# A change to a kernel

A Trainium2 kernel in raw Bass. Each change is traced through the code before it is run; then its result is given, and at the end why.

## The inputs

From the reference program:

~~~python
D_MODEL = 1024
BATCH = 1
SEQ = 512
DEPTH = 1
DEC_BATCH = 8
DEC_SEQ = 4
PAST_LEN = 4096
PAGE_SIZE = 128
HEAD_DIM = 64
Q_BLOCK = 128
NSA_HEADS = 8
NSA_KV_GROUPS = 2
NSA_HPG = NSA_HEADS // NSA_KV_GROUPS
CMP_LEN = 32
CMP_STRIDE = 16
CMP_HIDDEN = 2 * HEAD_DIM
SLC_LEN = 64
SLC_TOPN = 16
SLC_Q_BLOCK = 64
NSA_WIN = 512
FORCE_BONUS = 1.0e4
RWKV_HEADS = 8
RWKV_W = RWKV_HEADS * HEAD_DIM
R_DECAY = 64
R_ICLR = 64
R_GATE = 128
SHIFT_W = 3 * RWKV_W + R_DECAY + R_ICLR + R_GATE
GN_EPS = 64e-5
DIL_CONFIGS = ((128, 1), (512, 4), (2048, 16))
DIL_HPG = 4
DIL_HEADS = DIL_HPG * len(DIL_CONFIGS)
DIL_W = DIL_HEADS * HEAD_DIM
FF_HIDDEN = -(-8 * D_MODEL // (3 * 256)) * 256
NSA_Q = NSA_HEADS * HEAD_DIM
NSA_KV = 2 * NSA_KV_GROUPS * HEAD_DIM
NSA_GATE = 3 * NSA_HEADS
IN_SPLITS = (NSA_Q, NSA_KV, NSA_KV, NSA_KV, NSA_GATE, SHIFT_W, DIL_W, DIL_W, DIL_W, 3 * D_MODEL)
IN_W = sum(IN_SPLITS)
DEEPNORM_ALPHA = (2 * DEPTH) ** 0.25
DEEPNORM_BETA = (8 * DEPTH) ** -0.25
~~~

The reference program's inputs, by name, type and shape:

~~~text
x_prompt: float32 [1, 512, 1024]
x_sample: float32 [8, 4, 1024]
cache_nsa_cmp: float32 [1, 320, 2, 2, 128, 64]
cache_nsa_slc: float32 [1, 320, 2, 2, 128, 64]
cache_nsa_win: float32 [1, 8, 2, 2, 512, 64]
state_rwkv: float32 [1, 8, 8, 64, 64]
state_rwkv_shift: float32 [1, 8, 1, 1792]
cache_dil0: float32 [1, 8, 2, 4, 128, 64]
cache_dil1: float32 [1, 8, 2, 4, 512, 64]
cache_dil2: float32 [1, 8, 2, 4, 2048, 64]
page_table: int32 [8, 32]
c_prompt: float32 [1, 1024]
c_sample: float32 [8, 1024]
w_ada: float32 [1, 1024, 6144]
b_ada: float32 [1, 6144]
w_in: float32 [1, 1024, 8472]
phi_w1: float32 [1, 2, 32, 64, 128]
phi_pe: float32 [1, 2, 32, 64]
phi_w2: float32 [1, 2, 128, 64]
rw_mu: float32 [1, 1792]
rw_w0: float32 [1, 512]
rw_w2: float32 [1, 64, 512]
rw_a0: float32 [1, 512]
rw_a2: float32 [1, 64, 512]
rw_g2: float32 [1, 128, 512]
rw_kk: float32 [1, 512]
rw_ka: float32 [1, 512]
rw_rk: float32 [1, 8, 64]
rw_gn_g: float32 [1, 512]
rw_gn_b: float32 [1, 512]
w_br_a: float32 [1, 512, 1024]
w_br_b: float32 [1, 512, 1024]
w_br_c: float32 [1, 256, 1024]
w_o: float32 [1, 1024, 1024]
ln1_g: float32 [1, 1024]
ln1_b: float32 [1, 1024]
ln2_g: float32 [1, 1024]
ln2_b: float32 [1, 1024]
w_ffn1: float32 [1, 1024, 5632]
w_ffn2: float32 [1, 2816, 1024]
~~~

## The kernel

This version passes the check below. Parts that the changes do not touch are left out, as marked.

~~~python
import math
from contextlib import ExitStack
import numpy as np
import concourse.bass as bass
from concourse import mybir
P = 128
D = 1024
KD = D // P
SEQ = 512
DB, DT = 8, 4
NS = DB * DT
NT = SEQ + NS
HN = NT // 2
HD = 64
# ... lines 15 to 17 left out
GRP = 2
HPG = 4
# ... lines 20 to 24 left out
BIG = 1e30
DIL = ((128, 1), (512, 4), (2048, 16))
NC_P = (SEQ - 32) // 16 + 1
NC_S = (PAST + DT - 32) // 16 + 1
NBLK = PAST // 64 + 1
# ... lines 30 to 37 left out
AX = mybir.AxisListType.X
# ... lines 39 to 64 left out
def slopes(n):
    return [2.0 ** (-8.0 * (i + 1) / n) for i in range(n)]
class Chain:
    def __init__(self, eng, sem):
        self.eng, self.sem, self.n = eng, sem, 0
# ... lines 70 to 73 left out
def sem_maker(nc, ctx, phase):
# ... lines 75 to 78 left out
    def make(name):
        held.append(nc.alloc_semaphore(f"{phase}_{name}"))
# ... lines 81 to 84 left out
    return lambda name, shape, dt=F32: ctx.enter_context(nc.sbuf_tensor(f"{phase}_{name}", shape, dt))
def ps_maker(nc, ctx, phase):
    return lambda name, shape: ctx.enter_context(nc.psum_tensor(f"{phase}_{name}", shape, F32))
def conditioning(nc, a, m):
    with ExitStack() as ctx:
        sem, sb, ps = (f(nc, ctx, "ada") for f in (sem_maker, sb_maker, ps_maker))
# ... lines 91 to 95 left out
        wada = sb("wada", [P, 4, ADA_W])
# ... lines 97 to 185 left out
ADA_W = 2048
# ... lines 187 to 224 left out
    heads = [[next(p), i, p] for i, p in enumerate(programs)]
    while heads:
        first = min(heads, key=lambda x: (x[0], x[1]))
# ... lines 228 to 240 left out
        sem, sb, ps = (f(nc, ctx, "inp") for f in (sem_maker, sb_maker, ps_maker))
        self.nc, self.a, self.m = nc, a, m
        groups = [g for n in self.ORDER for g in GROUPS if TILE0[n] <= g[2] < TILE0[n] + TILES[n]]
        self.tiles = [(c + j * P, t0 + j, min(P, w - j * P)) for c, w, t0 in groups for j in range(-(-w // P))]
        of = lambda name: [n for n, x in enumerate(self.tiles) if 0 <= x[1] - TILE0[name] < TILES[name]]
# ... lines 246 to 250 left out
        self.wh, self.wl = sb("wh", [P, 2, KD, P], F32R), sb("wl", [P, 2, KD, P], F32R)
# ... lines 252 to 264 left out
        self.ch = sem("ch")
    def at(self, n, k=0.0):
# ... lines 267 to 300 left out
        elif n in self.gates:
# ... lines 302 to 317 left out
        ident, acc, o = self.m["ident"], self.acc, self.o
# ... lines 319 to 418 left out
    for g, (win, _) in enumerate(DIL):
# ... lines 420 to 432 left out
        for g, (win, _) in enumerate(DIL):
# ... lines 434 to 442 left out
    for name, w, heads, rows, cut in (("dil2", 2048, 8, 1, 28), ("dil1", 512, 8, 4, 4), ("win", 512, 4, 4, 4), ("dil0", 128, 8, 16, 1)):
# ... lines 444 to 451 left out
    first, last = 15, len(proj.tiles) - 2
# ... lines 453 to 463 left out
CH = 64
# ... lines 465 to 472 left out
class Mixer:
    def __init__(self, nc, a, m, ctx, proj):
        sem, sb, ps = (f(nc, ctx, "rw") for f in (sem_maker, sb_maker, ps_maker))
# ... lines 476 to 493 left out
        self.S = sb("S", [P, 4, HD])
# ... lines 495 to 502 left out
        self.B, self.C, self.D = ps("B", [P, 2, 512]), ps("C", [P, 2, 512]), ps("D", [P, 512])
        self.uses = 0
        self.pach, self.sach, self.nach = (sem(n) for n in ("pach", "sach", "nach"))
        self.consts, self.sht, self.ch, self.free = (sem(n) for n in ("consts", "sht", "ch", "free"))
        self.pbl, self.mixed, self.squashed, self.lora, self.lorad, self.squares, self.summed, self.rooted = (
            sem(n) for n in ("pbl", "mixed", "squashed", "lora", "lorad", "squares", "summed", "rooted"))
        self.bonused, self.bsum, self.cumd, self.exps, self.final, self.turned, self.tkept = (
            sem(n) for n in ("bonused", "bsum", "cumd", "exps", "final", "turned", "tkept"))
# ... lines 511 to 513 left out
        self.s0, self.x1, self.x1k, self.osp, self.ok, self.u, self.uk, self.sd, self.sk, self.od, self.oadd, self.cch = (
            sem(n) for n in ("s0", "x1", "x1k", "osp", "ok", "u", "uk", "sd", "sk", "od", "oadd", "cch"))
        self.mean, self.cen, self.var, self.std, self.gated, self.normed, self.nch, self.back, self.fin, self.fink = (
            sem(n) for n in ("mean", "cen", "var", "std", "gated", "normed", "nch", "back", "fin", "fink"))
    at = staticmethod(lambda h: (slice((h % 2) * 64, (h % 2) * 64 + 64), h // 2))
# ... lines 519 to 736 left out
    def chunk_tensor(self, pe):
        pos, at = self.pos, self.at
        half = (slice(0, CH), slice(CH, P))
# ... lines 740 to 836 left out
    def state_tensor(self, pe):
        pos, at, C, S = self.pos, self.at, self.C, self.S
# ... lines 839 to 889 left out
    def state_scalar(self, act):
        c = Chain(act, self.sach)
        nc, C = self.nc, self.C
# ... lines 893 to 907 left out
    def state_vector(self, dve):
        C, S = self.C, self.S
# ... lines 910 to 912 left out
        for c in range(NCH):
# ... lines 914 to 925 left out
            oc = self.m["obT"][:, :, c * CH:(c + 1) * CH]
# ... lines 927 to 992 left out
class SampleRecurrence:
    HR = HD // 2
    HH = HR // 2
    def __init__(self, nc, a, m, ot, sem, sb):
        self.a, self.out, self.ot = a, m["sample_state_out"], ot
        self.S = sb("sS", [P, self.HR, HD])
        self.tmp = sb("stmp", [P, self.HH, HD])[:, :, :]
        self.qs = sb("sq_", [P, DT, 6, HD])
        self.q = [self.qs[:, t] for t in range(DT)]
        self.vs = sb("vs", [P, DT, self.HR])
        self.sa = sb("sa", [P, self.HR])
        self.o = sb("o", [P, DT, self.HR])
        self.loaded, self.ch, self.done, self.back = (sem(s) for s in ("sloaded", "sch", "sdone", "sback"))
    def load(self, sp, part):
        st, HR = self.a["state_rwkv"][0].rearrange("b h i j -> (b h) i j"), self.HR
# ... lines 1008 to 1015 left out
    def vector(self, dve, start, pace):
# ... lines 1017 to 1020 left out
        for t in range(DT):
            r, d, k, kk, b = (self.q[t][:, j, :] for j in range(5))
            for i in range(2):
                at = start + pace * (2 * t + i)
                half = slice(i * self.HH, (i + 1) * self.HH)
# ... lines 1026 to 1060 left out
        sem, sb = (f(nc, ctx, "rws") for f in (sem_maker, sb_maker))
# ... lines 1062 to 1083 left out
class Compression:
    NSEQ = DB + 1
    NR = 6
    def __init__(self, nc, a, m, ctx):
        sem, sb, ps = (f(nc, ctx, "cmp") for f in (sem_maker, sb_maker, ps_maker))
# ... lines 1089 to 1101 left out
        self.per = sb("per", [32, P])
        self.peT = sb("peT", [P, 32])
        self.hc = sb("hc", [P, 2])
        first = sb("R", [P, 4, 2, 1024])
# ... lines 1106 to 1114 left out
        self.pT = ps("pT", [P, 4, 512])
# ... lines 1116 to 1151 left out
    def tensor(self, pe):
        m, pT, pH, pK, hid, w2 = self.m, self.pT, self.pH, self.pK, self.hid, self.w2
# ... lines 1154 to 1232 left out
    def scalar(self, act):
# ... lines 1234 to 1243 left out
        for w in range(len(self.steps)):
# ... lines 1245 to 1254 left out
            nc.scalar.activation(self.hid[:, w % 2, 0:nw], self.pH[:, w % 2, 0:nw], ACT.Gelu_apprx_tanh,
                                 bias=self.hc[:, c // 2:c // 2 + 1]).then_inc(self.act, 1)
    def vector(self, dve):
        m, pt = self.m, self.pt
        ch = Chain(dve, self.ix)
# ... lines 1260 to 1290 left out
                k = dve.tensor_copy(m["kcT"][gp, s, 0:NC_S], x[gp, 0:NC_S])
                if self.joint(i):
                    k = dve.tensor_copy(m["kcT"][gp, DB, 0:NC_P], x[gp, 257:257 + NC_P])
# ... lines 1294 to 1296 left out
                    k = dve.tensor_copy(m["vc"][0:n, s, h, gp], x[0:n, h * HD:(h + 1) * HD])
                if self.joint(i):
                    k = dve.tensor_copy(m["vc"][0:NC_P, DB, 0, gp], x[0:NC_P, 2 * HD:3 * HD])
# ... lines 1300 to 1313 left out
class Dilated:
    NK = 129
    PIECE = 43
    NB = 3
    def __init__(self, nc, a, m, ctx, cmp):
        sem, sb = (f(nc, ctx, "sdi") for f in (sem_maker, sb_maker))
# ... lines 1320 to 1322 left out
        self.qt = sb("qt", [NS, 768])
        self.q = sb("q", [P, 3, HD])
        self.bias = sb("bias", [P, 3, self.NK])
        self.s = sb("s", [P, 3, self.NK])
        self.st = sb("st", [P, 4, 3])
        self.tot = sb("tot", [P, 2])
        self.o = sb("o", [P, 3, 3, HD])
        self.oo = sb("oo", [P, HD])
        self.fl, self.qtr, self.qk, self.qst, self.loaded, self.sx, self.ex, self.ch, self.fin, self.ft, self.used = (
            sem(n) for n in ("fl", "qtr", "qk", "qst", "loaded", "sx", "ex", "ch", "fin", "ft", "used"))
        self.here = [sem(f"kv{i}") for i in range(self.NB)]
        keys = [[(g, 0, p) for p in range(3)] for g in range(3)]
# ... lines 1335 to 1363 left out
    def sync(self, sp):
# ... lines 1365 to 1367 left out
        sp.dma_start(self.bias[:, :, :], a["c_dbias"]).then_inc(self.loaded, 16)
        self.load(sp, 0)
        sp.wait_ge(self.qk, 2)
        sp.dma_start(a["QC"], self.qt[:, :]).then_inc(self.qst, 16)
# ... lines 1372 to 1374 left out
                         a["QC"].rearrange("q (g h d) -> q g h d", g=3, h=4)[:, :, h, :]).then_inc(self.loaded, 16)
        for i in range(1, len(self.order)):
            if i >= self.NB:
                sp.wait_ge(self.used, i - self.NB + 1)
# ... lines 1379 to 1384 stand in the diff
            sp.dma_start(x["qA"][g * HD:(g + 1) * HD, :, :],
                         a["PT"][t + g * 256:t + (g + 1) * 256, 0:SEQ].rearrange("(n d) t -> d n t", d=HD)).then_inc(m["queries_in"], 16)
        sp.dma_start(x["distc"], a["c_distc"].rearrange("n p k -> p n k")).then_inc(m["keys_in"], 16)
        sp.wait_ge(self.used, last + 1)
        for i, (name, col) in enumerate((("kvs", "slc"), ("kvw", "win"))):
            t = TILE0[name] * P
            sp.dma_start(x["kA"][:, i, :], a["PT"][t:t + P, 0:SEQ]).then_inc(m["keys_in"], 16)
            c = TM_COL[col] + P
            sp.dma_start(x["vA"][:, i, :, :], a["TM"][0:SEQ, c:c + P].rearrange("(k p) c -> p k c", p=P)).then_inc(m["keys_in"], 16)
        sp.wait_ge(self.used, last + 2)
        sp.dma_start(x["dist"], a["c_dist"].rearrange("n p k -> p n k")).then_inc(m["keys_in"], 16)
    def at(self, i, k):
        return 0.5 + 1.8 * i + k
    def tensor(self, pe):
# ... lines 1399 to 1408 left out
        pe.wait_ge(cmp.ok, len(cmp.steps))
        pe.transpose(cmp.pK[0:HD, 0, 0:P], self.oo[:, :], m["ident"][:, :]).then_inc(self.ft, 1)
    def scalar(self, act):
        nc, s, st = self.nc, self.s, self.st
        for g in range(3):
            yield self.at(self.order.index((g, 0, 2)), 1.7)
            act.wait_ge(self.sx, g + 1)
            nc.scalar.activation(s[:, g, :], s[:, g, :], ACT.Exp, bias=st[:, 0, g:g + 1], accum_out=st[:, 1, g:g + 1]).then_inc(self.ex, 1)
        yield self.at(len(self.order), -0.2)
        act.wait_ge(self.sx, 4)
# ... lines 1419 to 1426 stand in the diff
        c = Chain(dve, self.ch)
        yield -2
        dve.wait_ge(self.qtr, 1)
        dve.tensor_scalar(qt[:, 0:512], cmp.pH[0:NS, 1, :], HD ** -0.5, None, ALU.mult).then_inc(self.qk, 1)
        dve.tensor_scalar(qt[:, 512:768], cmp.pK[0:NS, 1, 0:256], HD ** -0.5, None, ALU.mult).then_inc(self.qk, 1)
        n = self.PIECE
        for i, (g, v, p) in enumerate(self.order):
            x = self.kv[:, i % self.NB]
            r = slice(p * n, (p + 1) * n)
# ... lines 1436 to 1439 left out
            if v == 0:
# ... lines 1441 to 1444 left out
                if p == 2:
                    yield self.at(i, 1.6)
                    c(dve.tensor_tensor(s[:, g, :], s[:, g, :], self.bias[:, g, :], ALU.add))
                    dve.tensor_reduce(st[:, 0, g:g + 1], s[:, g, :], AX, ALU.max, negate=True).then_inc(self.sx, 1)
            else:
                dve.wait_ge(self.ex, g + 1)
# ... lines 1451 to 1455 left out
        dve.tensor_reduce(tot[:, 0:1], st[:, 0, :], AX, ALU.min).then_inc(self.sx, 1)
# ... lines 1457 to 1459 left out
        dve.wait_ge(self.ex, 4)
# ... lines 1461 to 1466 left out
        dve.scalar_tensor_tensor(oo[:, :], o[:, 2, 0, :], st[:, 2, 2:3], oo[:, :], ALU.mult, ALU.add).then_inc(self.fin, 1)
# ... lines 1468 to 1471 left out
            dve.tensor_copy(m["ocT"][r, h // 2, SEQ:NT], cmp.pK[0:HD, 0, NS * h:NS * (h + 1)])
# ... lines 1473 to 1552 left out
def merge(nc, a, m):
    BR = (("w_br_a", "oaT", 4), ("w_br_b", "obT", 4), ("w_br_c", "ocT", 2))
    NB = 10
    with ExitStack() as ctx:
        sem, sb, ps = (f(nc, ctx, "mrg") for f in (sem_maker, sb_maker, ps_maker))
        w = sb("w", [P, 3, NB, P])
        wh, wl = sb("wh", [P, 2, NB, P], F32R), sb("wl", [P, 2, NB, P], F32R)
# ... lines 1560 to 1565 left out
        xloaded, xhigh, xlow, whigh, wlow, sig, done, used, ch, out, oused, merged = (
# ... lines 1567 to 1576 left out
        with nc.Block() as block:
# ... lines 1578 to 1610 left out
            def _(act):
                def weights(i):
                    act.wait_ge(loaded[i % 3], arrived(i))
                    if i >= 2:
                        act.wait_ge(done if i < KD + 2 else out, 3 * (i - 1) if i < KD + 2 else i - KD - 1)
                    nc.scalar.activation(wh[:, i % 2, 0:chunks(i)], w[:, i % 3, 0:chunks(i)], ACT.Copy).then_inc(whigh, 1)
# ... lines 1617 to 1662 left out
            def _(dve):
                c = Chain(dve, ch)
                def weights(i):
                    dve.wait_ge(whigh, i + 1)
                    split_low(dve, wl[:, i % 2, 0:chunks(i)], w[:, i % 3, 0:chunks(i)], wh[:, i % 2, 0:chunks(i)]).then_inc(wlow, 1)
# ... lines 1668 to 1706 left out
def feed_forward(nc, a, m):
# ... lines 1708 to 1712 left out
    with ExitStack() as ctx:
        sem, sb, ps = (f(nc, ctx, "ffn") for f in (sem_maker, sb_maker, ps_maker))
        fh, fl = sb("fh", [P, NF, NT], F32R), sb("fl", [P, NF, NT], F32R)
        w, wh, wl = m["fw"], m["fwh"], m["fwl"]
# ... lines 1717 to 1720 left out
        hsplit, whigh, wsplit, done, sd, used, used2, ch = (sem(s) for s in ("hsplit", "whigh", "wsplit", "done", "sd", "used", "used2", "ch"))
# ... lines 1722 to 1736 left out
        with nc.Block() as block:
# ... lines 1738 to 1791 left out
            def _(act):
                def shift(k):
# ... lines 1794 to 1799 left out
                    nc.scalar.activation(tmps[k % 3][:, 0:SEQ], m["xT"][:, k, 0:SEQ], ACT.Identity,
                                         bias=m["modT"][:, 3 * KD + k, 0:1], scale=m["modT"][:, 4 * KD + k, 0:1]).then_inc(shifted, 1)
# ... lines 1802 to 1805 left out
                def weights(i):
                    nk = PIECES[i][3]
                    act.wait_ge(loaded[i % 3], 16 * (i // 3))
                    act.wait_ge(done, i - 2)
                    nc.scalar.activation(wh[:, i % 3, 0:nk], w[:, i % 3, 0:nk], ACT.Copy).then_inc(whigh, 1)
# ... lines 1811 to 1836 left out
            def _(dve):
# ... lines 1838 to 1840 left out
                def scale(k):
# ... lines 1842 to 1862 left out
                def split(i):
                    nk = PIECES[i][3]
                    dve.wait_ge(whigh, i - 2)
                    split_low(dve, wl[:, i % 3, 0:nk], w[:, i % 3, 0:nk], wh[:, i % 3, 0:nk]).then_inc(wsplit, 1)
# ... lines 1867 to 1888 left out
                for j, (t, h) in enumerate(work):
                    if j % 2 == 0:
                        dve.wait_ge(turned, j + 1)
                        dve.tensor_copy(ys[j][0:rows(t), :], banks[0:rows(t), j % 8, :]).then_inc(kept[0], 1)
# ... lines 1893 to 1996 stand in the diff
                            pe.wait_ge(mread, 1)
                        pe.wait_ge(wl[l % 4], 16 * (l // 4 + 1))
                        modulation_step(pe, pM[:, :], m["cT"], wada[:, l % 4, :], l % KD).then_inc(mstep, 1)
                    if i in turn_at:
# ... lines 2001 to 2109 stand in the diff
                        dve.wait_ge(mturned, n + 1)
                        c(modulation_rows(dve, m, pM[:, :], (2 + 2 * n) * KD))
                        if n:
                            c(dve.tensor_scalar(m["modT"][:, 4 * KD:5 * KD, :], m["modT"][:, 4 * KD:5 * KD, :], 1.0, None, ALU.add))
# ... lines 2114 to 2131 stand in the diff
    HALVES = ((0, 33), (33, NBLK))
    with ExitStack() as ctx:
        sem, sb, ps = (f(nc, ctx, "sna") for f in (sem_maker, sb_maker, ps_maker))
        K = sb("K", [P, 6, 2048])
        V = sb("V", [P, 6, 2048])
        KT = sb("KT", [P, 8, 512])
        qd = sb("qd", [P, 2, HPG, NS])
        QD = sb("QD", [P, DB, 32])
        QX = sb("QX", [P, DB, 2, GRP, 32])
# ... lines 2141 to 2148 left out
        same = sb("same", [P, P])
# ... lines 2150 to 2152 left out
        score = sb("score", [P, 2, NBLK])
# ... lines 2154 to 2172 left out
        at = NBLK * NBLK + 33 * NBLK
# ... lines 2174 to 2178 left out
        pS = ps("pS", [P, 2, 512])
# ... lines 2180 to 2182 left out
        pO = ps("pO", [P, 512])
        lq_, lc, ln_, lt, lv, zero, built, kt, kk, su, sx, new, nadd = (sem(x) for x in (
# ... lines 2185 to 2188 left out
        mx, ex, tr, tk, pv, od, nt, nk, fin, ft, ch = (sem(x) for x in ("mx", "ex", "tr", "tk", "pv", "od", "nt", "nk", "fin", "ft", "ch"))
# ... lines 2190 to 2202 left out
        with nc.Block() as block:
# ... lines 2204 to 2234 left out
            def _(pool):
# ... lines 2236 to 2242 left out
                def keys(item):
                    if item in (4, 5):
                        pool.wait_ge(kt, 4 * (item - 3))
                    elif item >= 6:
                        pool.wait_ge(kt, last_turn(item - 6))
                    gather(K[:, slot_of(item)], 0, item, kg[slot_of(item)])
                def values(j):
                    dst, done, _ = value_home(j)
                    if j < 4:
                        pool.wait_ge(rk, 2)
                    elif j < 6:
                        pool.wait_ge(wpv, 2)
                    elif j < 8:
                        pool.wait_ge(kt, last_turn(j + 4))
                    elif j < 12:
                        pool.wait_ge(pv, 4)
                    elif j < 14:
                        pool.wait_ge(pv, 8)
                    else:
                        pool.wait_ge(kt, last_turn(j - 2))
                    gather(dst, 2, j, done)
# ... lines 2264 to 2283 left out
            def output(copy, i):
                f, g, n = i // 8, i // 4 % 2, i % 4
                r = slice((n % 2) * HD, (n % 2) * HD + HD)
                src = pK[g * HD:(g + 1) * HD, f, 0:P].rearrange("p (b g q n) -> p g n b q", b=4, g=2, q=DT)[:, g, n]
                copy(m["oaT"][r, 2 * g + n // 2, SEQ + 16 * f:SEQ + 16 * f + 16].rearrange("p (b q) -> p b q", q=DT), src)
            @block.tensor
            def _(pe):
                ident = m["ident"]
                def turn(k):
# ... lines 2293 to 2296 left out
                    else:
                        item = (k - 8) // 16 * 4 + b
# ... lines 2299 to 2315 left out
                def units():
# ... lines 2317 to 2392 left out
                def selected():
# ... lines 2394 to 2404 left out
                    def values(f, t):
                        n = 8 * f + t
                        pe.wait_ge(tk, n + 1)
                        if t == 0:
                            pe.wait_ge(wod if f == 0 else od, 2 if f == 0 else 1)
                        h, lq = t // 4, t % 4
                        homes = [value_home(8 * f + 4 * h + b) for b in range(4)]
                        for _, done, count in homes:
                            pe.wait_ge(done, count)
                        for j in range(4):
                            l = 4 * lq + 2 * (j % 2) + j // 2
                            for b in range(4):
                                v = homes[b][0].rearrange("p (g x) -> p g x", g=GRP)[:, :, l * HD:(l + 1) * HD]
                                i = pe.matmul(pO[32 * b:32 * b + 32, 256 + f * P:256 + (f + 1) * P], pp[:, n % 2, j * P + 32 * b:j * P + 32 * b + 32], v,
                                              start=(t == 0 and j == 0), stop=False)
                        i.then_inc(pv, 1)
# ... lines 2421 to 2444 left out
            def _(act):
                def units():
# ... lines 2447 to 2498 left out
            def _(dve):
                c = Chain(dve, ch)
                def first():
# ... lines 2502 to 2591 left out
                def selected():
                    late = []
                    for j in range(16):
# ... lines 2595 to 2601 left out
                        dve.sem_inc(sx, 1)
                def masked():
                    for f in range(2):
                        for w in range(8):
# ... lines 2606 to 2609 left out
                            dve.wait_ge(sx, 3 + 8 * f + w)
# ... lines 2611 to 2617 left out
                        dve.tensor_reduce(sst[:, f, 0:1], smax[:, f, :], AX, ALU.max, negate=True).then_inc(mx, 1)
                def last():
                    for f in range(2):
                        yield 72.5 if f == 0 else 96
                        dve.wait_ge(ex, 4 * f + 4)
# ... lines 2623 to 2628 left out
                weave(first(), window(), selected(), masked(), last())
                dve.wait_ge(ft, 1)
                for i in range(8):
                    output(dve.tensor_copy, i)
def build(nc, a):
    with ExitStack() as ctx:
        def sb(name, shape, dt=F32):
            return ctx.enter_context(nc.sbuf_tensor(name, shape, dt))
        m = {
            "ident": sb("ident", [P, P]), "headones": sb("headones", [P, P]),
# ... lines 2639 to 2644 stand in the diff
            m[name] = ctx.enter_context(nc.semaphore(name))
        with ExitStack() as mixer:
            m["obT"] = mixer.enter_context(nc.sbuf_tensor("obT", [P, 4, NT], F32))
            with ExitStack() as first:
                for name in ("hh", "hl"):
                    m[name] = first.enter_context(nc.sbuf_tensor(name, [P, KD, NT], F32R))
                for phase in FIRST:
                    phase(nc, a, m)
            for name, chunks in (("oaT", 4), ("ocT", 2)):
# ... lines 2654 to 2665 left out
            m["fw"] = mixer.enter_context(nc.sbuf_tensor("fw", [P, 3, KD, P], F32))
# ... lines 2667 to 2678 left out
def constants():
    c = {}
    c["ident"] = np.eye(P, dtype=np.float32)
    c["headones"] = np.kron(np.eye(2), np.ones((HD, HD))).astype(np.float32)
    c["reset"] = np.tile((np.arange(SEQ) % CH != 0).astype(np.float32), (P, 1))
    s, t = np.arange(P)[:, None] % CH, np.arange(CH)[None, :]
    mk = [((s // (2 * n) == t // (2 * n)) & (s // n % 2 == 0) & (t // n % 2 == 1)) for n in (1, 2, 4, 8, 16, 32)]
    mk += [s < t, s <= t, (s // 2 == t // 2) & (s % 2 == 1) & (t % 2 == 0), s == t]
    c["masks"] = np.stack(mk).astype(np.float32)
# ... lines 2688 to 2696 stand in the diff
    c["same"] = (r[:, None] // 4 == r[None, :] // 4).astype(np.float32)
    w, j = np.arange(2 * P)[:, None] * 16, np.arange(NBLK)[None, :] * 64
    c["ovl"] = ((w < j + 64) & (w + 31 >= j)).astype(np.float32)
    c["forced"] = np.tile(1e4 * np.isin(np.arange(NBLK), (0, NBLK - 2, NBLK - 1)), (P, 1)).astype(np.float32)
    c["tri"] = np.tril(np.ones((NBLK, NBLK)), -1).astype(np.float32)
    l = np.array([2 * lp + par for par in range(2) for lp in range(2)])
    x = np.concatenate([(4 * np.arange(P)[None, :] + l[:, None]).ravel(), 512 + np.arange(DT)])
    rel = 512 + q[:, None] - x[None, :]
    c["wbias"] = np.where((rel >= 0) & (rel <= 512), -slope[:, None] * rel, -BIG).astype(np.float32)
# ... lines 2706 to 2743 left out
    for i, (shape, name) in enumerate(_OUTS):
        args["o_" + name] = nc.dram_tensor(f"out_{i}_dram", shape, F32, kind="ExternalOutput").ap()
    for name, shape in _SCRATCH:
# ... lines 2747 to 2750 left out
~~~

## The check

Each version is built for the chip and then run in the instruction-level simulator with its race detector on. The run must end, and the outputs must be finite and agree with the reference within bounds. A version can fail by a data race, a semaphore race, a deadlock, NaN or inf, wrong values, a read of memory that it has not written, or a refusal by the build. The simulator fills memory that was never written with NaN and refuses most reads of bytes that still belong to an earlier tile.

## Change 1, to the kernel above

~~~diff
--- before.py
+++ after.py
@@ -1379,6 +1379,7 @@
             self.load(sp, i)
         last = len(self.order) - self.NB + 1
         x = prompt_tiles(m)
+        sp.dma_start(m["qscale"][:, :], a["c_qscale"]).then_inc(m["queries_in"], 16)
         sp.wait_ge(self.used, last)
         t = TILE0["qa"] * P
         for g in range(GRP):
@@ -1419,8 +1420,9 @@
         nc.scalar.activation(st[:, 3, :], st[:, 0, :], ACT.Exp, scale=-1.0, bias=self.tot[:, 0:1]).then_inc(self.ex, 1)
         yield 50
         qA = prompt_tiles(self.m)["qA"]
-        act.wait_ge(self.m["queries_in"], 32)
-        nc.scalar.activation(qA, qA, ACT.Copy, scale=HD ** -0.5).then_inc(self.m["queries_scaled"], 1)
+        act.wait_ge(self.m["queries_in"], 48)
+        for n in range(HPG):
+            nc.scalar.activation(qA[:, n, :], qA[:, n, :], ACT.Identity, scale=self.m["qscale"][:, n:n + 1]).then_inc(self.m["queries_scaled"], 1)
     def vector(self, dve):
         cmp, m = self.cmp, self.m
         q, qt, s, st, tot, o, oo = self.q, self.qt, self.s, self.st, self.tot, self.o, self.oo
@@ -1893,104 +1895,129 @@
 def prompt_attention(nc, a, m):
     SA = slopes(GRP * HPG)
     SC = slopes(12)
-    units = [(qt, "A", h) for qt in range(4) for h in range(8)] + [(qt, "C", h) for qt in range(4) for h in range(4)]
+    units = [(qt, "A", n) for qt in range(4) for n in range(HPG)] + [(qt, "C", n) for qt in range(4) for n in range(2)]
     NU = len(units)
-    mod_at = [4 + l for l in range(KD)] + [17 + l for l in range(KD)]
-    turn_at = [mod_at[KD - 1] + 3, mod_at[2 * KD - 1] + 3]
-    outs = [(31, 0, 4), (33, 4, 4), (35, 8, 4), (38, 12, 4), (46, 16, 4), (53, 20, 4)]
+    NA = 4 * HPG
+    mod_at = [2 + l for l in range(KD)] + [13 + l for l in range(KD)]
+    turn_at = [mod_at[KD - 1] + 2, mod_at[2 * KD - 1] + 2]
+    scale_at = 9
     with ExitStack() as ctx:
         sem, sb, ps = (f(nc, ctx, "pat") for f in (sem_maker, sb_maker, ps_maker))
         qC = sb("qC", [P, 6, SEQ])
         kC = sb("kC", [P, 6, SEQ])
         vC = sb("vC", [P, 4, 768])
         qA, kA, vA, dist, distc = (prompt_tiles(m)[n] for n in ("qA", "kA", "vA", "dist", "distc"))
-        s = sb("s", [P, 3, 3, SEQ])
-        pT = sb("pT", [P, 2, 3, SEQ])
-        st = sb("st", [P, 6, 4, 4])
-        tot = sb("tot", [P, 6, 2])
-        oc = sb("oc", [P, NU // 2, P])
+        s = sb("s", [P, 3, 3, 2, SEQ])
+        pT = sb("pT", [P, 3, 2, SEQ])
+        dg = sb("dg", [P, 2, 6, P])
+        st = sb("st", [P, 4, 4, 6])
+        tot = sb("tot", [P, 4, 2, 2])
         pS = ps("pS", [P, 3, 512])
         pX = ps("pX", [P, 2, 512])
         pO = ps("pO", [P, 2, 512])
         pM = ps("pM", [P, 512])
         wada = sb("wada", [P, 4, ADA_W])
         mm = sb("mm", [P, 2, 512])
-        qs, sc, sr, sx, sxt, ex, ee, tr, tk, pv, oe, ch = (
-            sem(n) for n in ("qs", "sc", "sr", "sx", "sxt", "ex", "ee", "tr", "tk", "pv", "oe", "ch"))
+        qs, sc, sr, sxt, ex, ee, diag, tr, tk, pv, oe, ch = (
+            sem(n) for n in ("qs", "sc", "sr", "sxt", "ex", "ee", "diag", "tr", "tk", "pv", "oe", "ch"))
         wl = [sem(f"wl{i}") for i in range(4)]
         mstep, mevac, mturned, mread = (sem(n) for n in ("mstep", "mevac", "mturned", "mread"))
-        loadedC, oturned, okept = sem("loadedC"), sem("oturned"), sem("okept")
+        loadedC = sem("loadedC")
         NLOADC = 16 * 3
-        def branch(u, b):
-            qt, kind, h = units[u]
+        def keys(u, b):
+            qt, kind, _ = units[u]
+            if kind == "A":
+                return (0, NC_P) if b == 0 else (0, (qt + 1) * P)
+            k0 = max(0, qt - 1) if b == 0 else 0
+            return k0, (qt + 1 - k0) * P
+        def head(u, j):
+            qt, kind, n = units[u]
+            return HPG * j + n if kind == "A" else 2 * n + j
+        def operands(u, b, j):
+            qt, kind, n = units[u]
             qc = slice(qt * P, (qt + 1) * P)
+            r = slice(j * HD, (j + 1) * HD)
+            k0, w = keys(u, b)
             if kind == "A":
-                g, n = h // HPG, h % HPG
-                r = slice(g * HD, (g + 1) * HD)
-                if b == 0:
-                    return qA[r, n, qc], m["kcT"][r, DB, 0:NC_P], 0, NC_P, [m["vc"][0:NC_P, DB, 0, r]], SA[h], distc[:, qt, 0:NC_P]
-                return (qA[r, n, qc], kA[r, b - 1, 0:(qt + 1) * P], 0, (qt + 1) * P,
-                        [vA[:, b - 1, k, r] for k in range(qt + 1)], SA[h], dist[:, 0, (3 - qt) * P:SEQ])
-            r = slice((h % 2) * HD, (h % 2) * HD + HD)
-            t = 2 * b + h // 2
-            k0 = max(0, qt - 1) if b == 0 else 0
-            c0 = (4 * b + h) * HD
-            return (qC[r, t, qc], kC[r, t, k0 * P:(qt + 1) * P], k0 * P, (qt + 1 - k0) * P,
-                    [vC[:, k, c0:c0 + HD] for k in range(k0, qt + 1)], SC[4 * b + h],
-                    dist[:, 1 + b, (3 - qt + k0) * P:SEQ])
-        others = lambda u: len([x for x in range(u) if units[x][1] == "C"])
+                return qA[r, n, qc], m["kcT"][r, DB, 0:NC_P] if b == 0 else kA[r, b - 1, 0:w]
+            return qC[r, 2 * b + n, qc], kC[r, 2 * b + n, k0 * P:k0 * P + w]
+        def bias(u, b, j):
+            qt, kind, n = units[u]
+            k0, w = keys(u, b)
+            if kind == "A":
+                return (distc[:, qt, 0:w] if b == 0 else dist[:, 0, (3 - qt) * P:SEQ]), SA[head(u, j)]
+            return dist[:, 1 + b, (3 - qt + k0) * P:SEQ], SC[4 * b + head(u, j)]
+        def value_tiles(u, b, j):
+            qt, kind, n = units[u]
+            k0, w = keys(u, b)
+            if kind == "A":
+                r = slice(j * HD, (j + 1) * HD)
+                return [m["vc"][0:NC_P, DB, 0, r]] if b == 0 else [vA[:, b - 1, k, r] for k in range(qt + 1)]
+            c = (4 * b + head(u, j)) * HD
+            return [vC[:, k, c:c + HD] for k in range(k0, qt + 1)]
+        def tiles(u, b):
+            return -(-keys(u, b)[1] // P)
+        def items(u, b):
+            return [(0, 1)] if tiles(u, b) <= 2 else [(0,), (1,)]
+        first = [0]
+        for w in range(3 * NU):
+            first.append(first[-1] + len(items(w // 3, w % 3)))
+        others = lambda u: max(0, u - NA)
         with nc.Block() as block:
             @block.sync
             def _(sp):
+                def weights(l):
+                    t = (2 + 2 * (l // KD)) * KD * P
+                    sp.dma_start(wada[:, l % 4, :], a["w_ada"][0, l % KD * P:(l % KD + 1) * P, t:t + ADA_W]).then_inc(wl[l % 4], 16)
+                for l in range(4):
+                    weights(l)
                 for buf, name in ((qC, "qc"), (kC, "kc")):
                     t = TILE0[name] * P
                     sp.dma_start(buf[:, :, :], a["PT"][t:t + 768, 0:SEQ].rearrange("(n p) t -> p n t", p=P)).then_inc(loadedC, 16)
                 c = TM_COL["vc"]
                 sp.dma_start(vC[:, :, :], a["TM"][0:SEQ, c:c + 768].rearrange("(k p) c -> p k c", p=P)).then_inc(loadedC, 16)
-                for l in range(2 * KD):
-                    if l >= 4:
-                        sp.wait_ge(mstep, l - 3)
-                    t = (2 + 2 * (l // KD)) * KD * P
-                    sp.dma_start(wada[:, l % 4, :], a["w_ada"][0, l % KD * P:(l % KD + 1) * P, t:t + ADA_W]).then_inc(wl[l % 4], 16)
+                for l in range(4, 2 * KD):
+                    sp.wait_ge(mstep, l - 3)
+                    weights(l)
                 new_cache_rows(sp, a, m["token_rows_out"])
             @block.tensor
             def _(pe):
                 def score(u, b):
-                    if u:
-                        pe.wait_ge(sr, 3 * (u - 1) + b + 1)
-                    q, k, _, n, _, _, _ = branch(u, b)
-                    pe.matmul(pS[:, b, 0:n], q, k, start=True, stop=True).then_inc(sc, 1)
+                    w = 3 * u + b
+                    if w >= 2:
+                        pe.wait_ge(sr, 2 * w - 1)
+                    for j in range(2):
+                        q, k = operands(u, b, j)
+                        pe.matmul(pS[:, (2 * w + j) % 3, 0:keys(u, b)[1]], q, k, start=True, stop=True).then_inc(sc, 1)
                 def turn(u, b):
                     w = 3 * u + b
-                    pe.wait_ge(ex, 3 * u + b + 1)
-                    if w >= 2:
-                        pe.wait_ge(tk, w - 1)
-                    n = branch(u, b)[3]
-                    for k in range(-(-n // P)):
-                        c = min(P, n - k * P)
-                        i = pe.transpose(pX[0:c, w % 2, k * P:(k + 1) * P], s[:, u % 3, b, k * P:k * P + c], m["ident"][:, :])
-                    i.then_inc(tr, 1)
-                def values(u):
-                    if u >= 2:
+                    pe.wait_ge(diag, u + 1)
+                    n, at = keys(u, b)[1], tiles(u, b) * P
+                    for x, heads in enumerate(items(u, b)):
+                        item = first[w] + x
+                        if item >= 2:
+                            pe.wait_ge(tk, item - 1)
+                        for y, j in enumerate(heads):
+                            for k in range(tiles(u, b)):
+                                c = min(P, n - k * P)
+                                i = pe.matmul(pX[0:c, item % 2, y * at + k * P:y * at + (k + 1) * P], s[:, u % 3, b, j, k * P:k * P + c],
+                                              dg[:, u % 2, 3 * j + b, :], start=True, stop=True)
+                        i.then_inc(tr, 1)
+                def values(u, b):
+                    w = 3 * u + b
+                    if b == 0 and u >= 2:
                         pe.wait_ge(oe, u - 1)
-                    for b in range(3):
-                        pe.wait_ge(tk, 3 * u + b + 1)
-                        vs = branch(u, b)[4]
-                        for k, v in enumerate(vs):
-                            i = pe.matmul(pO[:, u % 2, b * HD:(b + 1) * HD], pT[0:v.shape[0], u % 2, b, k * P:(k + 1) * P], v,
-                                          start=(k == 0), stop=(k == len(vs) - 1))
+                    pe.wait_ge(tk, first[w + 1])
+                    vs = [value_tiles(u, b, j) for j in range(2)]
+                    for k in range(len(vs[0])):
+                        for j in range(2):
+                            v = vs[j][k]
+                            i = pe.matmul(pO[j * HD:(j + 1) * HD, u % 2, 0:P], v, pT[0:v.shape[0], w % 3, j, k * P:(k + 1) * P],
+                                          start=(b == 0 and k == 0), stop=(b == 2 and k == len(vs[0]) - 1))
                     i.then_inc(pv, 1)
-                def out(n):
-                    _, first, count = outs[n]
-                    pe.wait_ge(oe, 2 * (first + count))
-                    if n:
-                        pe.wait_ge(okept, n)
-                    else:
-                        pe.wait_ge(mread, 2)
-                    for j in range(count):
-                        i = pe.transpose(pM[:, j * P:(j + 1) * P], oc[:, first + j, :], m["ident"][:, :])
-                    i.then_inc(oturned, 1)
-                for i in range(NU + 6):
+                pe.wait_ge(m["queries_scaled"], HPG)
+                pe.wait_ge(m["keys_in"], 16 * 6)
+                for i in range(NU + 3):
                     if i in mod_at:
                         l = mod_at.index(i)
                         if l == KD:
@@ -2001,109 +2028,114 @@
                         n = turn_at.index(i)
                         pe.wait_ge(mevac, n + 1)
                         modulation_turn(pe, pM[:, :], mm[:, n], m["ident"]).then_inc(mturned, 1)
+                    if i == NA:
+                        pe.wait_ge(qs, 6)
+                    if i < NU:
+                        score(i, 0)
+                    if 3 <= i:
+                        values(i - 3, 2)
                     if 2 <= i < NU + 2:
                         turn(i - 2, 0)
+                    if i < NU:
+                        score(i, 1)
+                    if 2 <= i < NU + 2:
                         turn(i - 2, 1)
+                        values(i - 2, 0)
                     if i < NU:
-                        if i == 0:
-                            pe.wait_ge(m["queries_scaled"], 1)
-                            pe.wait_ge(m["keys_in"], 16 * 6)
-                        elif i == 32:
-                            pe.wait_ge(qs, 1)
-                        for b in range(3):
-                            score(i, b)
+                        score(i, 2)
                     if 2 <= i < NU + 2:
                         turn(i - 2, 2)
-                    if 3 <= i < NU + 3:
-                        values(i - 3)
-                    for n in range(len(outs)):
-                        if outs[n][0] == i:
-                            out(n)
+                        values(i - 2, 1)
             @block.scalar
             def _(act):
-                for i in range(NU + 6):
-                    if i == 8:
-                        act.wait_ge(loadedC, NLOADC)
-                        nc.scalar.activation(qC[:, :, :], qC[:, :, :], ACT.Copy, scale=HD ** -0.5).then_inc(qs, 1)
+                def exps(u, b):
+                    w = 3 * u + b
+                    for j in range(2):
+                        x = s[:, u % 3, b, j, 0:keys(u, b)[1]]
+                        act.wait_ge(sr, 2 * w + j + 1)
+                        nc.scalar.activation(x, x, ACT.Exp, scale=-1.0, bias=st[:, u % 4, 0, 3 * j + b:3 * j + b + 1],
+                                             accum_out=st[:, u % 4, 1, 3 * j + b:3 * j + b + 1]).then_inc(ex, 1)
+                def keep(u, b):
+                    w = 3 * u + b
+                    n = tiles(u, b) * P
+                    r = min(keys(u, b)[1], P)
+                    if w >= 3:
+                        act.wait_ge(pv, w - 2)
+                    for x, heads in enumerate(items(u, b)):
+                        item = first[w] + x
+                        act.wait_ge(tr, item + 1)
+                        nc.scalar.activation(pT[0:r, w % 3, heads[0]:heads[-1] + 1, 0:n],
+                                             pX[0:r, item % 2, 0:len(heads) * n].rearrange("p (j q) -> p j q", q=n), ACT.Copy).then_inc(tk, 1)
+                for i in range(NU + 2):
+                    if scale_at <= i < scale_at + 6:
+                        if i == scale_at:
+                            act.wait_ge(loadedC, NLOADC)
+                        t = i - scale_at
+                        nc.scalar.activation(qC[:, t, :], qC[:, t, :], ACT.Identity, scale=m["qscale"][:, HPG + t:HPG + t + 1]).then_inc(qs, 1)
                     if i + 1 in turn_at:
                         n = turn_at.index(i + 1)
                         act.wait_ge(mstep, KD * (n + 1))
                         nc.scalar.activation(mm[:, n, :], pM[:, :], ACT.Copy).then_inc(mevac, 1)
-                    if 2 <= i < NU + 2:
-                        u = i - 2
-                        if u >= 2:
-                            act.wait_ge(pv, u - 1)
-                        for b in range(3):
-                            n = branch(u, b)[3]
-                            r = min(n, P)
-                            c = -(-n // P) * P
-                            w = 3 * u + b
-                            act.wait_ge(tr, w + 1)
-                            nc.scalar.activation(pT[0:r, u % 2, b, 0:c], pX[0:r, w % 2, 0:c], ACT.Copy).then_inc(tk, 1)
-                    for n, (at, first, count) in enumerate(outs):
-                        if at + 1 == i or (i == NU + 5 and at == i):
-                            act.wait_ge(oturned, n + 1)
-                            x = pM[:, :].rearrange("p (c q) -> p c q", c=4)
-                            if n < 4:
-                                nc.scalar.activation(m["oaT"][:, :, n * P:(n + 1) * P], x, ACT.Copy).then_inc(okept, 1)
-                            else:
-                                for j in range(2):
-                                    qt = 2 * (n - 4) + j
-                                    k = nc.scalar.activation(m["ocT"][:, :, qt * P:(qt + 1) * P], x[:, 2 * j:2 * j + 2], ACT.Copy)
-                                k.then_inc(okept, 1)
-                    if i < NU:
-                        for b in range(3):
-                            n = branch(i, b)[3]
-                            act.wait_ge(sx, 3 * i + b + 1)
-                            nc.scalar.activation(s[:, i % 3, b, 0:n], s[:, i % 3, b, 0:n], ACT.Exp, bias=st[:, i % 6, 0, b:b + 1],
-                                                 accum_out=st[:, i % 6, 1, b:b + 1]).then_inc(ex, 1)
-                        if units[i][1] == "C":
-                            act.wait_ge(sxt, others(i) + 1)
-                            nc.scalar.activation(st[:, i % 6, 3, 0:3], st[:, i % 6, 0, 0:3], ACT.Exp, scale=-1.0,
-                                                 bias=tot[:, i % 6, 0:1]).then_inc(ee, 1)
+                    for b in range(3):
+                        if i >= 2:
+                            keep(i - 2, b)
+                        if i < NU:
+                            exps(i, b)
+                    if i < NU and units[i][1] == "C":
+                        act.wait_ge(sxt, others(i) + 1)
+                        e = st[:, i % 4, 3, :]
+                        nc.scalar.activation(e, e, ACT.Exp).then_inc(ee, 1)
             @block.vector
             def _(dve):
                 c = Chain(dve, ch)
-                dve.wait_ge(m["keys_in"], 16 * 6)
                 def biased(u, b):
-                    _, _, _, n, _, slope, dm = branch(u, b)
-                    dve.wait_ge(sc, 3 * u + b + 1)
-                    if u >= 3:
-                        dve.wait_ge(tr, 3 * (u - 3) + b + 1)
-                    dve.scalar_tensor_tensor(s[:, u % 3, b, 0:n], dm, -slope, pS[:, b, 0:n], ALU.mult, ALU.add).then_inc(sr, 1)
-                def top(u, b):
-                    n = branch(u, b)[3]
-                    dve.wait_ge(sr, 3 * u + b + 1)
-                    x = st[:, u % 6, 0, b:b + 1]
-                    if units[u][1] == "A" and b == 0:
-                        c(dve.tensor_reduce(x, s[:, u % 3, b, 0:n], AX, ALU.max, negate=True))
-                        dve.tensor_scalar(x, x, 1e20, None, ALU.min).then_inc(sx, 1)
-                    else:
-                        dve.tensor_reduce(x, s[:, u % 3, b, 0:n], AX, ALU.max, negate=True).then_inc(sx, 1)
+                    w = 3 * u + b
+                    for j in range(2):
+                        x, slope = bias(u, b, j)
+                        n = keys(u, b)[1]
+                        dve.wait_ge(sc, 2 * w + j + 1)
+                        if u >= 3:
+                            dve.wait_ge(tr, first[w - 9 + 1])
+                        dve.tensor_tensor_reduce(s[:, u % 3, b, j, 0:n], pS[:, (2 * w + j) % 3, 0:n], x, -slope, 1e20, ALU.add, ALU.min,
+                                                 st[:, u % 4, 0, 3 * j + b:3 * j + b + 1]).then_inc(sr, 1)
+                pair = lambda x: x.rearrange("p (j b) -> p j b", j=2)
+                def shares(u):
+                    top, e, t = pair(st[:, u % 4, 0, :]), pair(st[:, u % 4, 3, :]), tot[:, u % 4, 0, :]
+                    dve.wait_ge(sr, 6 * u + 6)
+                    c(dve.tensor_reduce(t, top, AX, ALU.min))
+                    dve.tensor_tensor(e, t.unsqueeze(2).to_broadcast([P, 2, 3]), top, ALU.subtract).then_inc(sxt, 1)
                 def weights(u):
-                    qt, kind, h = units[u]
-                    dve.wait_ge(ex, 3 * u + 3)
-                    den, w, e = (st[:, u % 6, j, 0:3] for j in (1, 2, 3))
+                    qt, kind, n = units[u]
+                    dve.wait_ge(ex, 6 * u + 6)
+                    den, w, e = (st[:, u % 4, x, :] for x in (1, 2, 3))
                     if kind == "A":
-                        g = m["gateP"][:, qt, 3 * h:3 * h + 3]
+                        g = m["gateP"][:, qt, :].rearrange("p (j n b) -> p j n b", j=GRP, n=HPG)[:, :, n, :]
                         c(dve.tensor_scalar(den, den, 1e-30, None, ALU.max))
                         c(dve.reciprocal(den, den))
-                        c(dve.tensor_tensor(w, den, g, ALU.mult))
+                        c(dve.tensor_tensor(pair(w), pair(den), g, ALU.mult))
                     else:
+                        t = tot[:, u % 4, 1, :]
                         dve.wait_ge(ee, others(u) + 1)
                         c(dve.tensor_tensor(den, den, e, ALU.mult))
-                        c(dve.tensor_reduce(tot[:, u % 6, 1:2], den, AX, ALU.add))
-                        c(dve.reciprocal(tot[:, u % 6, 1:2], tot[:, u % 6, 1:2]))
-                        c(dve.tensor_scalar(w, e, tot[:, u % 6, 1:2], None, ALU.mult))
-                def combine(u):
-                    h = units[u][2]
-                    dve.wait_ge(pv, u + 1)
-                    o = oc[:, u // 2, (h % 2) * HD:(h % 2) * HD + HD]
-                    x = lambda b: pO[:, u % 2, b * HD:(b + 1) * HD]
-                    w = lambda b: st[:, u % 6, 2, b:b + 1]
-                    c(dve.tensor_scalar(o, x(0), w(0), None, ALU.mult))
-                    c(dve.scalar_tensor_tensor(o, x(1), w(1), o, ALU.mult, ALU.add))
-                    dve.scalar_tensor_tensor(o, x(2), w(2), o, ALU.mult, ALU.add).then_inc(oe, 1)
+                        c(dve.tensor_reduce(t, pair(den), AX, ALU.add))
+                        c(dve.reciprocal(t, t))
+                        c(dve.tensor_tensor(pair(w), pair(e), t.unsqueeze(2).to_broadcast([P, 2, 3]), ALU.mult))
+                    if u >= 2:
+                        dve.wait_ge(tr, first[3 * (u - 1)])
+                    dve.tensor_tensor(dg[:, u % 2, :, :], m["ident"][:, :].unsqueeze(1).to_broadcast([P, 6, P]),
+                                      w.unsqueeze(2).to_broadcast([P, 6, P]), ALU.mult).then_inc(diag, 1)
+                def output(u):
+                    qt, kind, n = units[u]
+                    qc = slice(qt * P, (qt + 1) * P)
+                    dve.wait_ge(pv, 3 * u + 3)
+                    if kind == "A":
+                        r = slice((n % 2) * HD, (n % 2) * HD + HD)
+                        for j in range(2):
+                            i = dve.tensor_copy(m["oaT"][r, 2 * j + n // 2, qc], pO[j * HD:(j + 1) * HD, u % 2, 0:P])
+                    else:
+                        i = dve.tensor_copy(m["ocT"][:, n, qc], pO[:, u % 2, 0:P])
+                    i.then_inc(oe, 1)
+                dve.wait_ge(m["keys_in"], 16 * 6)
                 for i in range(NU + 4):
                     if i - 1 in turn_at:
                         n = turn_at.index(i - 1)
@@ -2114,18 +2146,16 @@
                         dve.sem_inc(mread, 1)
                     if i < NU:
                         biased(i, 0)
+                    if i >= 4:
+                        output(i - 4)
+                    if i < NU:
                         biased(i, 1)
-                        top(i, 0)
-                        biased(i, 2)
-                        top(i, 1)
-                        top(i, 2)
-                        if units[i][1] == "C":
-                            dve.wait_ge(sx, 3 * i + 3)
-                            dve.tensor_reduce(tot[:, i % 6, 0:1], st[:, i % 6, 0, 0:3], AX, ALU.min).then_inc(sxt, 1)
                     if 1 <= i <= NU:
                         weights(i - 1)
-                    if i >= 4:
-                        combine(i - 4)
+                    if i < NU:
+                        biased(i, 2)
+                        if units[i][1] == "C":
+                            shares(i)
 def sample_nsa(nc, a, m):
     W = 512
     NU = 8 + 64
@@ -2639,6 +2669,7 @@
             "prm": sb("prm", [P, NPROW]), "gateP": sb("gateP", [P, 4, 24]),
             "cT": sb("cT", [P, KD, 32]),
             "modT": sb("modT", [P, MODT, 1 + DB]),
+            "qscale": sb("qscale", [P, HPG + 6]),
         }
         for name in ("copied", "shift_rows_out", "token_rows_out", "sample_state_out", "prompt_state_out", "y_out0", "y_out1",
                      "queries_in", "queries_scaled", "keys_in"):
@@ -2688,9 +2719,12 @@
     c["lane"] = (np.arange(P, dtype=np.int32) % 8).reshape(P, 1)
     rel = np.arange(P)[:, None] - np.arange(SEQ)[None, :] + SEQ - P
     ok = [rel >= 0] + [(rel >= 0) & (rel <= w) & (rel % d == 0) for w, d in DIL]
-    c["dist"] = np.stack([np.where(o, rel, BIG) for o in ok]).astype(np.float32)
+    c["dist"] = np.stack([np.where(o, -rel, -BIG) for o in ok]).astype(np.float32)
     rel = np.arange(SEQ).reshape(4, P, 1) - (16 * np.arange(32) + 31)
-    c["distc"] = np.where(rel >= 0, rel, BIG).astype(np.float32)
+    c["distc"] = np.where(rel >= 0, -rel, -BIG).astype(np.float32)
+    half = np.arange(P) // HD
+    slope = [np.array(slopes(GRP * HPG))[HPG * half + n] for n in range(HPG)] + [np.array(slopes(12))[2 * t + half] for t in range(6)]
+    c["qscale"] = (HD ** -0.5 / np.stack(slope, 1)).astype(np.float32)
     r = np.arange(P)
     q, slope = r // 4 % 4, np.array(slopes(8))[r // 16 % 2 * 4 + r % 4]
     c["cbias"] = (-slope[:, None] * (PAST + q[:, None] - 16 * np.arange(NC_S) - 31)).astype(np.float32)
~~~

### Trace

1. The hunks, in order.
- Dilated `sync`: new DMA of `c_qscale` into `m["qscale"]`, +16 on `queries_in`.
- Dilated `scalar`: wait 32 becomes 48; one qA scaling becomes four with `queries_scaled` +1 each.
- `prompt_attention` setup: 24 units (16 A, 8 C), two heads each. `s` is [P,3,3,2,512], `pT` [P,3,2,512], `dg` is new, `oc` is gone, `st`/`tot` have 4 slots. PSUM: `pS` 3 banks, `pX` 2, `pO` 2, `pM` 1. `sx`, `oturned`, `okept` go; `diag` comes.
- `sync`: four `wada` loads move first.
- `tensor`: `score`, `turn`, `values` rewritten per branch. `scalar`: `exps`, `keep`, qC scaling in six parts. `vector`: `biased` fused with the row minimum, `shares`, `weights`, `output`.
- `build` and `constants`: `qscale` tile, negated `dist`/`distc`, `c["qscale"]`.

2. Who writes `qscale` before its first read? `sp.dma_start(m["qscale"][:, :], a["c_qscale"])` adds 16, the two qA loads add 32, and ScalarE waits for 48. That is the full sum, so no partial count can pass it. PE then waits `queries_scaled` for `HPG` = 4. The later reads for qC are on ScalarE behind the same wait. `keys_in`: distc 16, two of kA and two of vA 64, dist 16, in all 96 = 16*6.

3. Numbers of the new bias. pS holds qk/(8·slope), x is -rel, and the fused result times `-slope` is the negated score, if the instruction scales the sum. The minimum with 1e20 is then minus the maximum. `exps` computes exp(-s + top) = exp(score - max). In a fully masked compressed row s is slope·1e30 and top is 1e20, so exp gives 0; den becomes 1e-30, its reciprocal 1e30, and 0·1e30 is 0. No NaN there. In `shares`, e = t - top is max_b - M, at most 0, which is right for the C weights. The `qscale` columns match `head`: A row half j uses slope 4j+n, C column t uses 2t+half, the same as 4b+2n+j for t = 2b+n.

4. PSUM space: 3+2+2+1 = 8 banks, exactly the size. `pX` use: two heads with at most 2 tiles take 2·2·128 = 512 columns; one head with 4 tiles also 512. It fits one bank.

5. `score`, by hand. Item k = 2w+j writes bank k%3, whose last user is item k-3, and DVE's `sr` counts the items it has consumed.
- w=0: items 0, 1 go to banks 0, 1, both fresh.
- w=1: items 2, 3 go to banks 2 and 0. Item 3 reuses the bank of item 0, so `sr` ≥ 1 is needed.
- w=2: items 4, 5 go to banks 1, 2; prior items 1, 2; needed `sr` ≥ 3; the wait is 2·2-1 = 3.
- w=30: items 60, 61; prior items 57, 58; needed 59; the wait is 59. w=71: wait 141, prior item 140, right.

The guard is `if w >= 2: pe.wait_ge(sr, 2 * w - 1)`. At w=1 it is false, and the wait of 1 that the formula would give is not issued. Question: does something else order item 3 after the read of item 0?

6. PE at i=0: `score(0, 0)`; `values` needs i ≥ 3, `turn` needs i ≥ 2, `mod_at` starts at 2, and `i == NA` is false. Next comes `score(0, 1)`. So four matmuls go out back to back with only the `queries_scaled` and `keys_in` waits before the loop. The reader is DVE: `dve.wait_ge(sc, 1)`, then `tensor_tensor_reduce(... pS[:, 0, 0:31] ...)`. Item 3 writes `pS[:, 0, 0:128]`, which covers these columns. `sc` orders the read after item 0 only. Nothing orders item 3's write after the read, nor the read before it. The old code gave each branch its own bank and waited `sr` from u=1 on, so this case is new. The Trainium skill's PSUM page says a TensorE write and a VectorE read in one bank and quadrant at the same time raise a collision and return wrong data. Both touch all 128 partitions. This stands as an unordered pair.

7. `turn` and `keep`. pX item reuse: `tk` ≥ item-1 means item-2 was kept, correct from item 2 on for two banks. `pT` slot w%3: `pv` ≥ w-2 means values w-3 is done, and the values run in order of w, as (u,0), (u,1) in iteration u+2 and (u,2) at the head of u+3. `s` slot u%3: `tr` ≥ first[w-8] covers all items of w-9. Each closes.

8. `dg` slot u%2: `tr` ≥ first[3(u-1)] covers every turn of unit u-2. `st` slot u%4: `weights(u)` waits `ex` 6u+6 before `biased(u+4)` overwrites the top values, so ScalarE's bias reads are over.

9. `pO`: `values(u,0)` waits `oe` ≥ u-1, so output(u-2) has finished with the bank. The start flag is on b=0, k=0 for each j; j=0 fills partitions 0-63 and j=1 64-127. `first_mm` clears only the quadrants written, so neither head clears the other's bits.

10. Could the engines lock up? In iteration i, DVE's `biased(i,0)` needs `score(i,0)`, which PE issues first. `output(i-4)` needs values(i-4,2), from PE iteration i-1. `score(i,2)` waits `sr` 6i+3, which is `biased(i,1)` j=0, fed by `score(i,1)`. `turn(i-2)` needs `diag` i-1, made in DVE iteration i-1. `keep(i-2,2)` needs `pv` 3(i-2), given by values(i-3,2). `qs` reaches 6 at ScalarE iteration 14, before PE's i=16. No cycle appears.

11. Modulation: steps at 2..9, turn at 11, evacuation at ScalarE i=10, read by DVE at i=12, and the second group at 13 is behind `mread`. This holds.

12. Space: `s` grows 18432 bytes, `dg` adds 6144, `oc` frees 12288; about 12 KiB net per partition. The total cannot be formed from the printed lines. The fused DVE instruction has one PSUM input and one SBUF input, which is allowed.

13. Weighing: one fault is found, and it stands in the first unit: item 3 overwrites bank 0 with no wait on item 0's reader. It is unordered on every schedule, and the detector meets it before any output is compared. The remaining risk is space or an argument rule at the build, for which no printed line speaks. The forecast is a data race on `pS` bank 0 between PE and DVE.

Verdict before the run: it fails with a data race (chance of passing: 6 in 100).

### Result

The version failed with a data race.

~~~text
PsumBankConflict: PSUM bank conflict (core 0): PE WRITE(pat_pS) and the earlier PE WRITE(pat_pS) both use PSUM bank 0, partitions 0-31, and nothing orders them: the earlier instruction is PE instruction #7485 and engine PE is only synchronized with PE instructions through #7484. PSUM collision: two Tensor Engine matmuls from different row tiles (stationary operands at SBUF partitions 0 and 64, tiling mode 64x128) write the same PSUM bank quadrant (partitions 0-127 and 0-127) without ordering. The PE array runs different row tiles of one tiling mode concurrently; on trn2 this is NRT error 1004 (PSUM_COLLISION) at 4 or more fp32 columns per matmul and silently wrong sums at 1-2 columns.
Prior Instruction I-12900 :  PE Matmult wait:S[keys_in]>=96 out=[dt.float32@pat_pS_set:[[1536, 128], [1, 31]]] in=[dt.float32@kcvc_set+2048:[[4608, 64], [1, 31]], dt.float32@shared_set:[[8256, 64], [1, 128]]] start_tensor_calc=True stop_tensor_calc=True tile_size=(64, 128) tile_position=(0, 0)  update:S[pat_sc]++1
Current Instruction I-12903 :  PE Matmult out=[dt.float32@pat_pS_set:[[1536, 128], [1, 128]]] in=[dt.float32@shared_set+531136:[[8256, 64], [1, 128]], dt.float32@shared_set+528384:[[8256, 64], [1, 128]]] start_tensor_calc=True stop_tensor_calc=True tile_size=(64, 128) tile_position=(64, 0)  update:S[pat_sc]++1
~~~

## Trying a fix

Steps 5 and 6 found the missing wait. The message names another pair on it: matmul I-12900, row tile 0, and I-12903, row tile 64, are items 0 and 3 in `pS` bank 0. Waiting for `sr` 1 at w=1 orders the DVE read and both writes.

~~~diff
--- before.py
+++ after.py
@@ -1985,5 +1985,5 @@
                 def score(u, b):
                     w = 3 * u + b
-                    if w >= 2:
+                    if w >= 1:
                         pe.wait_ge(sr, 2 * w - 1)
                     for j in range(2):
~~~

At w=1 the wait is for 1. DVE gives it after `sc` 1 and the read of item 0, so item 3 follows both accesses; every later reuse already had its count. DVE's first `biased` needs only item 0 and `keys_in`, so no lock-up is added. The build has already been passed. What remains is a hidden second fault, most likely in values: the scaling and the minimum inside `tensor_tensor_reduce`, or the diagonal matmuls. Chance of passing: 83 in 100.

The patched version passed the check.

The pass confirms that a wait at w=1 closes the reported conflict; the patched version was not run on a chip. The patch cures the fault. It gives up issuing `score(0, 1)` ahead of DVE's read of item 0, and no part of the change. One correction to the forecast: "needs only item 0 and `keys_in`" holds for j=0 alone, since that call also waits for `sc` 2 at j=1.

## Why change 1 failed

The Trainium skill's PSUM page supplies the deciding rule: different row tiles may not write one bank at the same time, and software must order them, so PE's program order is not enough. With three banks and two heads in turn, every reuse crosses row tiles. Before the change, the `sr` wait stood before each reuse. A chip is exposed too: the page gives error 1004 at 4 or more columns, and early scores can be overwritten unread.

The trace in hindsight. The forecast of a data race was right, and steps 5 and 6 decided it. Their counts hold on recount.

Step 13 is false in its pair: "a data race on `pS` bank 0 between PE and DVE". The reported pair is two PE writes. The PE/DVE hazard comes from the same missing wait, but it is not the one reported. Step 6 had the facts and never asked about row tiles.

Step 3 rested on a conditional reading of the fused instruction, and step 12 left the space total open. The patched version keeps both, which settles them for this check.

To carry over. When matmuls from different row tiles take turns in a PSUM bank, check every reuse of the bank, the first included, for a wait. Without a wait or an explicit drain, treat two PE writes from different row tiles of one tiling mode into the same bank and quadrant as unordered.
